# A change to a kernel

A Trainium2 kernel in Tile. Each change is traced through the code before it is run; then its result is given, and at the end why.

## The inputs

From the reference program:

~~~python
D_MODEL = 1024
BATCH = 1
SEQ = 256
DEPTH = 1
CHUNK = 64
Q_BLOCK = 128
HEAD_DIM = 64
D_MIX = D_MODEL
SB_HEADS = 8
SB_WIDTH = SB_HEADS * HEAD_DIM
RW_WIDTH = D_MIX - SB_WIDTH
RW_HEADS = RW_WIDTH // HEAD_DIM
DECAY_LORA = 64
AAA_LORA = 64
GATE_LORA = 128
RW_PROJ = 3 * RW_WIDTH + DECAY_LORA + AAA_LORA + GATE_LORA
PROJ_WIDTH = 3 * SB_WIDTH + RW_PROJ
D_FF = 2816
FFN_HALF = 0.5
RMS_EPS = 1e-6
LNX_EPS = 64e-5
GRID_W = 64
CTX_LEN = 256
EPS = 1e-6
N_HEADS = 8
HEAD_DIM_2 = D_MODEL // 16
QK_W = N_HEADS * 2 * HEAD_DIM_2
V_W = N_HEADS * 2 * HEAD_DIM_2
ATTN_SCALE = HEAD_DIM_2 ** -0.5
ROT_FREQS = HEAD_DIM_2 // 4
ROPE_BASE = 10000.0
LAMBDA_STD = 0.1
F_GROUPS = 4
F_GROUP_DIM = D_MODEL // 8
F_W = F_GROUPS * F_GROUP_DIM
Q_OFF = 0
K_OFF = Q_OFF + QK_W
V_OFF = K_OFF + QK_W
F_OFF = V_OFF + V_W
GA_OFF = F_OFF + F_W
GF_OFF = GA_OFF + D_MODEL
PROJ_W = GF_OFF + D_MODEL
N_GROUPS = 4
EXPERTS_PER_GROUP = 4
N_EXPERTS = N_GROUPS * EXPERTS_PER_GROUP
def setup_inputs(seed=0):
    out = dict(first_inputs(seed))
    for name, value in second_inputs(seed + 1).items():
        if name != "x":
            out[name + "_2"] = value
    return out
def setup_inputs(seed=0):
    import zlib
    import numpy as np
    out = dict(_drawn_inputs(seed))
    spreads = {}
    factors = {'sb_q_norm': 3.624,
     'sb_k_norm': 3.914,
     'rw_w2': 5.597,
     'rw_a0': 3.681,
     'rw_k_k': 4.615,
     'rw_k_a': 3.308,
     'rw_ln_w': 3.91,
     'rw_ln_b': 8.0,
     'norm_ffn2': 3.319,
     'b_mod_2': 3.524,
     'norm1_g_2': 8.0,
     'norm2_g_2': 6.545,
     'lam_q1_2': 64.0,
     'lam_k1_2': 64.0,
     'lam_q2_2': 5.192,
     'lam_k2_2': 4.702,
     'subln_g_2': 8.0,
     'b_router_group_2': 8.0,
     'b_router_expert_2': 8.0,
     'final_g_2': 8.106}
    for name, (base, spread) in spreads.items():
        noise = np.random.default_rng([zlib.crc32(name.encode()), seed]).standard_normal(out[name].shape)
        drawn = base * np.exp(spread * noise) if base else spread * noise
        out[name] = __import__('jax').numpy.asarray(drawn.astype(out[name].dtype))
    for name, factor in factors.items():
        out[name] = (out[name] * factor).astype(out[name].dtype)
    return out
~~~

## The kernel

This version passes the check below. Parts that the changes do not touch are left out, as marked.

~~~python
import itertools
import math
from contextlib import ExitStack
import numpy as np
import concourse.bass as bass
import concourse.tile as tile
from concourse import mybir
F32 = mybir.dt.float32
F32R = mybir.dt.float32r
I32 = mybir.dt.int32
AF = mybir.ActivationFunctionType
OP = mybir.AluOpType
AX = mybir.AxisListType
PSUM = bass.MemoryType.PSUM
T, D, FF = 256, 1024, 2816
EPS = 1e-6
KAP = math.exp(-0.5)
BIG = 1024.0
LAM_INIT = 0.8 - 0.6 * math.exp(0.0)
VEC = {}
_n = 0
for _k, _w in (("n1", 8), ("nm", 8), ("n2", 8), ("g1n", 8), ("g2n", 8), ("sbq", 1), ("sbk", 1),
# ... lines 23 to 26 left out
NV = _n
def constants():
# ... lines 29 to 64 left out
    for cc in (c1, c):
        off, parts, o = {}, [], 0
        for k, v in cc.items():
            v = np.asarray(v, np.float32)
            off[k] = (o, v.shape[1])
            o += v.shape[1]
            parts.append(v)
        out.append((np.ascontiguousarray(np.concatenate(parts, 1)), off))
    return out
(CST1, OFF1), (CST2, OFF2) = constants()
CFG = dict(
    w={"c": 21.4, "z": 6.45, "t": 3.54, "x": 0.93, "u": 0.77, "p": 1.74, "q": 5.56, "e": 7, "a": 3.58,
       "v": 0.58, "o": 2.14, "g": 16.23, "m0": 0.93, "m": 4.02, "ss": 1.8, "prep": 20, "nt": 27.85, "c2": 1.01,
       "od": 1.94, "gp": 8.5, "gb": 1.04, "vx": 0.63, "vu": 0.93, "ot": 2.37, "lo": 0.49, "lm": 1.64,
       "xv": 0.31, "tf": 3.04},
    hp=100, hot={"r": 100, "c": 50, "w": 100, "a": 50},
    nm=17, m1=4,
    order=("sssssssssssssssssssssssssssssssssrrssssPrrrrrrrsrrrrrVrrrrrrrrrrrvvvvvvvvvvvvrvrvrvrvGarvrvvrvarrvrr"
           "rrrrrabbrrrrrrrbmCWrrrrmmaammabbbamaababbabrrmmambbrrarrmmarrbrampmbbpppaambmpppppaabbcwwwwbmwwwwbmw"
           "wwwmmmmccwwwwrrmmcccwwCwWmmcrrccccrrmccrrrrrcmmcmmccrgggrmmrrrmcrrccccrrgrrccrrcmrrrrcmcgwrrcGcrrrcr"
           "ccrcrcgrmccrcccgccccwwccccccccccccwwwwwwwwwwwwwwwwwww"),
    raw=4, hi=3, fp=1, f0=(1, 0), mi=13, ri=5, hn=(9, 11),
    ffn={"4": 16, "2": 11, "1": 2, "m": 12},
    mid={"r4": 9, "r2": 6, "r1": 7, "rm": 16, "v4": 3, "s4": 6, "sm": 6, "gm": 4, "m2": 2, "mm": 2, "pm": 4, "cm": 4, "c1": 2},
    blk={"4": 9, "2": 5, "1": 7, "m": 25}, att={"4": 6, "2": 9},
    moe={"4": 4, "xe": 2, "oh": 2, "h": 3, "1": 2, "m": 16}, raws=(5, 4, 4))
class Stop(Exception):
    pass
def body(tc, I, out, dbg=None, stop=None, R=None):
    nc = tc.nc
    es = ExitStack()
    with es:
        try:
            _body(tc, nc, es, I, out, dbg or {}, stop, dict(CFG, **(R or {})))
        except Stop:
            pass
def _body(tc, nc, es, I, out, dbg, stop, R):
    pool = lambda name, bufs, **k: es.enter_context(tc.tile_pool(name=name, bufs=bufs, **k))
# ... lines 103 to 107 left out
    split = hs.enter_context(tc.tile_pool(name="split", bufs=1, reuse_waits="tile"))
    ph = ExitStack()
    es.enter_context(ph)
    PE, ACT, DVE, POOL = nc.tensor, nc.scalar, nc.vector, nc.gpsimd
    P = {"s": "", "tag": {"a": "s", "b": "s", "p": "r", "g": "r"}, "ps": 0, "n": 0, "n2": 0, "busy": False}
    gens, prio = {}, {}
    def phase(name):
        ph.close()
        P["pool"] = ph.enter_context(tc.tile_pool(name=name, bufs=1, reuse_waits="tile"))
        P["psum"] = ph.enter_context(tc.tile_pool(name="ps" + name, bufs=1, space=PSUM, reuse_waits="tile"))
        P["pairs"] = name == "mid"
        P["b"] = R[name]
        return P["pool"]
    def a4(name, dt=F32):
        return P["att"].tile([128, 1024], dt, name=name, tag="a4", bufs=R["att"]["4"])
    def a2(name, dt=F32):
        return P["att"].tile([128, 512], dt, name=name, tag="a2", bufs=R["att"]["2"])
    def alloc(kind, w, name, dt, tag=None):
        if kind == "2" and P.get("ffn2"):
            return a2(name, dt)
        t = (P["tag"].get(P["s"], P["s"]) if tag is None else tag) + kind
        if t not in P["b"]:
            t = kind
        return P["pool"].tile([128, w], dt, name=name, tag="k" + t, bufs=P["b"][t])
    def t4(name, dt=F32, tag=None):
        return alloc("4", 1024, name, dt, tag)
    def t2(name, dt=F32, tag=None):
        return alloc("2", 512, name, dt, tag)
    def t1(name, dt=F32, tag=None):
        return alloc("1", 256, name, dt, tag)
    def sm(name, w=16):
        assert w <= 32
        return alloc("m", 32, name, F32, None)[:, :w]
    def pa(name):
        t = pp.tile([128, 512], F32, name=name, tag="A", bufs=4)
        return t
    def pc(name, t):
        t = P["psum"].tile([128, 1024], F32, name=name, tag=t, bufs=1)
        return t
    def grab(keep=0):
        while len(P["free"]) <= keep:
            yield True
        return P["free"].pop()
    def pc2(name, t=None):
        if t is None:
            P["n2"] += 1
            t = "CD"[P["n2"] % 2]
        if P["pairs"]:
            t = pc(name, t)
            return [t[:, 0:512], t[:, 512:1024]]
        return [P["psum"].tile([128, 512], F32, name=name, tag=f"{t}{n}", bufs=1) for n in range(2)]
    def start(key, g, off=None):
        gens[key], prio[key] = g, None if off is None else tc.cur_priority + off
    def step(key, n=None):
        s0, p0 = P["s"], tc.cur_priority
        P["s"] = key
        if prio[key] is not None:
            tc.cur_priority = prio[key]
        run(gens[key], n)
        P["s"] = s0
        if prio[key] is not None:
            prio[key] = tc.cur_priority
            tc.cur_priority = p0
    def f32(ap):
        return ap.bitcast(F32)
    def dump(name, ap):
        if name in dbg:
            nc.gpsimd.dma_start(dbg[name], ap)
    def tables(name):
        tc.keep_in_program_order(ACT.preload_act_table_set(name + "_and_others"))
    def mark(name):
        if stop == name:
            raise Stop()
    mm = PE.matmul
    def mm3(o, l, r, first, last):
        mm(o, l[0], r[0], start=first, stop=False)
        mm(o, l[0], r[1], start=False, stop=False)
        mm(o, l[1], r[0], start=False, stop=last)
    nraw = [0]
    def raw_tile():
        return st.tile([128, 2048], F32, name="raw", tag="raw", bufs=R["raw"])
    def load_rows(src, k):
        n, i = R["raws"], nraw[0] % sum(R["raws"])
        if i < n[0]:
            raw = P["raw1"].tile([128, 2048], F32, name="rawa", tag="rawa", bufs=n[0])
        elif i < n[0] + n[1]:
            raw = raw_tile()
        else:
            raw = P["raw2"].tile([128, 2048], F32, name="rawb", tag="rawb", bufs=n[2])
        nraw[0] += 1
        nc.sync.dma_start(raw, src.rearrange("(p k) n -> p (k n)", k=k))
        return raw
    def load(src, nk, n, parts=1):
        raw = raw_tile()
        rv, sv = raw[:, :nk * n].rearrange("p (k n) -> p k n", k=nk), src.rearrange("(k p) n -> p k n", p=128)
        m = nk // parts
        for i in range(parts):
            nc.sync.dma_start(rv[:, m * i:m * i + m], sv[:, m * i:m * i + m])
        return raw
    def split_w(raw, i, sub=None, later=False):
        hi, lo = (split.tile([128, 1024], F32R, name=n, tag=n, bufs=R["hi"]) for n in ("hi", "lo"))
        r = raw[:, 1024 * i:1024 * i + 1024]
        with tc.high_priority(R["hp"] if P["ps"] else 1):
            ACT.activation(hi, r, AF.Copy)
            low = lambda: (sub or DVE).tensor_tensor(lo, r, f32(hi), op=OP.subtract)
            if not later:
                low()
        return hi, lo, low
    def picker(hl_, n):
        per = 1024 // n
        def w(k):
            s_ = slice(n * (k % per), n * (k % per) + n)
            return hl_[k // per][0][:, s_], hl_[k // per][1][:, s_]
        return w
    def chunk(src, nk, n):
        raw = load(src, nk, n)
        return picker([split_w(raw, i) for i in range(nk * n // 1024)], n)
    def cols(w, c0, n, k0=0, nk=8):
        return chunk(w[k0 * 128:(k0 + nk) * 128, c0:c0 + n], nk, n)
    def fm256(w, c0, h, l, nk=8, wk=None, ps=None):
        wk = wk() if wk else cols(w, c0, 256, 0, nk)
        ps = pa("pj") if ps is None else ps
        for f in range(2):
            for k in range(nk):
                wh, wl = wk(k)
                s_ = slice(128 * f, 128 * f + 128)
                mm3(ps[:, 256 * f:256 * f + 256], (wh[:, s_], wl[:, s_]), (h(k), l(k)), k == 0, k == nk - 1)
        return ps
# ... lines 236 to 240 left out
        ps = pa("pj")
# ... lines 242 to 250 left out
    def proj_tm_steps(w, c0, h, l, ps):
        for kh in range(2):
# ... lines 253 to 256 left out
            for k in range(4):
                K = 4 * kh + k
# ... lines 259 to 266 left out
    def wait(name):
        return -max(R["w"][name], 0.01)
    def follow(streams, order):
        late = []
        def advance(k):
            P["s"] = k
            p0, off = tc.cur_priority, R["hot"].get(k, 0)
            tc.cur_priority = p0 - off
            c = next(streams[k], None)
            tc.cur_priority += off
            return c is not True
        def retry():
            for k in dict.fromkeys(late):
                while k in late and advance(k):
                    late.remove(k)
        for k in order:
            if k.isupper():
                if k.lower() not in late:
                    advance(k.lower())
            elif k in late or not advance(k):
                late.append(k)
            elif late:
                retry()
# ... lines 290 to 298 left out
    def proj_tm(w, c0, h, l, ps, pre=None):
        for kh in range(2):
            wk = pre[kh]() if pre else cols(w, c0, 512, 4 * kh, 4)
            for k in range(4):
                K = 4 * kh + k
                wh, wl = wk(k)
                for b in range(2):
                    s = slice(128 * b, 128 * b + 128)
                    mm(ps[b], h(K)[:, s], wh, start=K == 0, stop=False)
                    mm(ps[b], h(K)[:, s], wl, start=False, stop=False)
                    mm(ps[b], l(K)[:, s], wh, start=False, stop=K == 7)
            yield
    def last3(wk, lh, ps, first, last):
        for b in range(len(ps)):
            for n in range(2):
                s_ = slice(512 * n, 512 * n + 512)
                for f in range(2):
                    wh, wl = wk(f)
                    mm3(ps[b][n], lh(f, b), (wh[:, s_], wl[:, s_]), first and f == 0, last and f == 1)
    def down256(w, j, lh, ps, first, last, by_block=False):
# ... lines 319 to 332 left out
    def yield_value(g):
        while True:
            try:
                next(g)
            except StopIteration as e:
                return e.value
    def run(g, n=None):
        k = 0
        while n is None or k < n:
            try:
                next(g)
            except StopIteration:
                return False
            k += 1
        return True
    c1 = cp.tile([128, CST1.shape[1]], F32, name="c1")
    vec = cp.tile([128, NV], F32, name="vec")
    C = lambda k: c1[:, OFF1[k][0]:OFF1[k][0] + OFF1[k][1]]
    V = lambda k, i=0, n=1: vec[:, VEC[k][0] + i:VEC[k][0] + i + n]
    x = []
    nc.sync.dma_start(vec, I["vecs"])
    for b in range(2):
        xb = cp.tile([128, D], F32, name=f"x{b}")
# ... lines 356 to 358 left out
    ones = cp.tile([128, 128], F32, name="ones")
    POOL.memset(ones, 1.0)
    ident = cp.tile([128, 128], F32, name="ident")
    POOL.affine_select(out=ident, in_=ones, pattern=[[1, 128]], compare_op=OP.is_equal, fill=0.0, base=0,
                       channel_multiplier=-1)
    H = [cp.tile([128, 1024], F32R, name=f"H{i}") for i in range(4)]
    K4 = [cp.tile([128, 1024], F32, name=f"K{i}") for i in range(4)]
    nhalf = cp.tile([128, 32], F32, name="nhalf")
    POOL.memset(nhalf, -0.5)
    nones = cp.tile([128, 128], F32, name="nones")
    POOL.memset(nones, -1.0)
    tt = DVE.tensor_tensor
    top, bot = slice(0, 64), slice(64, 128)
    halves = (top, bot)
    def rsqrt(o, ss, scale, eps, n):
        ms = sm("ms", n)
        DVE.tensor_scalar(ms, ss, scale, eps, op0=OP.mult, op1=OP.add)
        POOL.tensor_tensor(o, ms, nhalf[:, :n], op=OP.pow)
    def mean_square(o, xb, scratch):
        ss, ms = sm("ss", 2), sm("ms", 1)
        for n in range(2):
            s_ = slice(512 * n, 512 * n + 512)
            ACT.activation(scratch[:, s_], xb[:, s_], AF.Square, scale=1.0 / 32, accum_out=ss[:, n:n + 1])
        POOL.tensor_scalar(ms, ss[:, 0:1], EPS, ss[:, 1:2], op0=OP.add, op1=OP.add)
        POOL.tensor_tensor(o, ms, nhalf[:, :1], op=OP.pow)
    def normed(xs, name):
        res, rss = [], []
        for b in range(2):
            xn, rs = t4(name), sm("rs", 1)
            mean_square(rs, xs[b], xn)
            res.append(xn)
            rss.append(rs)
        for b in range(2):
            for n in range(2):
                s_ = slice(512 * n, 512 * n + 512)
                DVE.tensor_scalar(res[b][:, s_], xs[b][:, s_], rss[b], None, op0=OP.mult)
        return res
    def hl(name, tag=None):
        if tag == "H":
            h, l = H[0:2], H[2:4]
        else:
            h = [t4(name + "h", F32R, tag) for _ in range(2)]
            l = [t4(name + "l", F32R, tag) for _ in range(2)]
        v = lambda ts: (lambda k: ts[k // 4][:, 256 * (k % 4):256 * (k % 4) + 256])
        return v(h), v(l)
    def tslot(pss, k):
        return pss[(0, 2, 1, 3)[k % 4]][:, 256 * (k // 4):256 * (k // 4) + 256]
# ... lines 406 to 422 left out
    def split2(dh, dl, src):
        ACT.activation(dh, src, AF.Copy)
        tt(dl, src, f32(dh), op=OP.subtract)
# ... lines 426 to 429 left out
        part = lambda t, n: t[:, 512 * n:512 * n + 512]
        def square(b, n):
            ACT.activation(part(xn[b], n), part(xs[b], n), AF.Square, scale=1.0 / 32, accum_out=ss[b][:, n:n + 1])
        def rstd(b):
            ms = sm("ms", 1)
            POOL.tensor_scalar(ms, ss[b][:, 0:1], EPS, ss[b][:, 1:2], op0=OP.add, op1=OP.add)
            POOL.tensor_tensor(rs[b], ms, nhalf[:, :1], op=OP.pow)
        def scaled(b, n):
            DVE.tensor_scalar(part(xn[b], n), part(xs[b], n), rs[b], None, op0=OP.mult)
        def transposed(b):
            for k in range(8):
                PE.transpose(tslot(pss, k)[:, 128 * b:128 * b + 128], xn[b][:, 128 * k:128 * k + 128], ident)
        with tc.manual_schedule(engines={mybir.EngineType.Activation, mybir.EngineType.DVE, mybir.EngineType.Pool}):
# ... lines 443 to 464 left out
            def low(k):
                if bias is None:
                    DVE.scalar_tensor_tensor(l(k), tslot(pss, k), sc(k), f32(h(k)), op0=OP.mult, op1=OP.subtract)
                else:
                    tt(l(k), ts[k], f32(h(k)), op=OP.subtract)
# ... lines 470 to 486 left out
    def swiglu(xs, g, wg, wu, wd, pre=None):
# ... lines 488 to 495 left out
        acc = [pc2("acc") for _ in range(2)]
        nch = FF // 256
        pend = None
        def down(j, hT, order=False):
            s_ = lambda f, b: slice(256 * f + 128 * b, 256 * f + 128 * b + 128)
            down256(wd, j, lambda f, b: (hT[0][:, s_(f, b)], hT[1][:, s_(f, b)]), acc, j == 0, j == nch - 1, order)
# ... lines 502 to 517 left out
        def add(b, n):
            o = xs[b][:, 512 * n:512 * n + 512]
            DVE.scalar_tensor_tensor(o, acc[b][n], 0.5, o, op0=OP.mult, op1=OP.add)
        M["evac"] = add
        yield
    SC = cp.tile([128, 8, 32], F32, name="SC")
    def silu_c():
        POOL.memset(SC, 0.0)
        for r, nm in ((0, "c"), (1, "cc")):
            ACT.activation(SC[:, :, r], V(nm, 0, 8), AF.Silu)
    modF = cp.tile([128, 3, 4, 4, 2], F32, name="modF")
    sh2p, sc2p, n2p = (cp.tile([128, 8], F32, name=n) for n in ("sh2p", "sc2p", "n2p"))
# ... lines 530 to 534 left out
        tt(t, t, mrow[c], op=OP.add)
# ... lines 536 to 547 left out
    def mod_bcast(hl_, j):
        pg, q = pa("gbp"), slice(32 * j, 32 * j + 1)
        for n in range(2):
            mm(pg, onesr[q], hl_[n][q], start=n == 0, stop=n == 1, tile_position=(32 * j, 0))
        return pg
    w2i = I["w_in_2"]
    col = lambda t: (lambda k: t[:, k:k + 1])
    def modv(name, v, r, norm=None):
        t = cp.tile([128, 8], F32, name=name)
        src = modF[:, v // 2, :, 2 * (v % 2):2 * (v % 2) + 2, r].rearrange("p b j -> p j b")
        tv = t.rearrange("p (j b) -> p j b", j=2)
        if norm is None:
            DVE.tensor_copy(tv, src)
        else:
            DVE.tensor_scalar(tv, src, 1.0, None, op0=OP.add)
            tt(t, t, V(norm, 0, 8), op=OP.mult)
        mods[name] = t
    mod_src = lambda c, k: I["w_mod_2"][128 * k:128 * k + 128, 2048 * c:2048 * c + 2048]
    loaded, todo = {}, [(c, k) for c in range(3) for k in range(8)]
    def mod_load():
        c, k = todo.pop(0)
        loaded[c, k] = [(a4 if "att" in P else t4)("wm") for _ in range(2)]
        for n in range(2):
            nc.sync.dma_start(loaded[c, k][n], mod_src(c, k)[:, 1024 * n:1024 * n + 1024])
    def modulation():
        mrs = [cp.tile([128, 512], F32, name=f"modr{i}") for i in range(2)]
        for c in range(3):
            mr = mrs[c % 2]
            for kh in range(2):
                ps = pa("modp")
                for k in range(4 * kh, 4 * kh + 4):
                    wm = loaded.pop((c, k), None)
                    if wm is None:
                        todo.remove((c, k))
                        raw = st.tile([128, 2048], F32, name="raw", tag="raw", bufs=R["raw"])
# ... lines 583 to 640 left out
    def context_values(n):
        h, l = hl("", "H")
        ps = [pa("vcp") for _ in range(2)]
        yield from proj_tm_steps(w2i, 2048 + 512 * n, h, l, ps)
        for b in range(2):
            ACT.activation(K4[2 + b][:, 512 * n:512 * n + 512], ps[b], AF.Copy)
# ... lines 647 to 651 left out
    for i, _ in enumerate(swiglu(x, gain("n1"), I["ffn1_gate"], I["ffn1_up"], I["ffn1_down"], pre)):
        if i > 1 and i % 2 and len(loaded) < R["m1"]:
            mod_load()
    FIRST = (0, 256)
# ... lines 656 to 667 left out
    omu = cp.tile([128, 14], F32, name="omu")
    DVE.tensor_scalar(omu, V("mu", 0, 14), -1.0, 1.0, op0=OP.mult, op1=OP.add)
    def shift_mix(ps, xo, mu0):
        uom = [(ps[:, 256 * j:256 * j + 256], xo[:, 256 * j:256 * j + 256], mu0 + j) for j in range(2)]
        for u, o, m in uom:
            ACT.activation(o, u, AF.Copy, scale=omu[:, m:m + 1])
        for u, o, m in uom:
            DVE.scalar_tensor_tensor(o[:, 1:], u[:, 0:255], V("mu", m), o[:, 1:], op0=OP.mult, op1=OP.add)
    def done():
        M["h"] = M.get("h", 0) + 1
    def win256(c):
        return psq[c] if c in psq else (yield from fm256_steps(win, c, M["hT"], M["lT"]))
    def proj4(c0, mu0, name, xo=None):
        xo = xo or t4(name)
        for i in range(2):
            ps = yield from win256(c0 + 256 * i)
            shift_mix(ps, xo[:, 512 * i:512 * i + 512], mu0 + 2 * i)
        M[name] = xo
        done()
    def rwkv():
        hT, lT = M["hT"], M["lT"]
# ... lines 689 to 692 left out
        ps = yield from win256(3072)
# ... lines 694 to 731 left out
        DVE.tensor_tensor_scan(cs, E1, sw, 0.0, op0=OP.mult, op1=OP.add)
        tt(sw, cs, sw, op=OP.subtract)
# ... lines 734 to 739 left out
        tt(kk, kk, sq, op=OP.mult)
# ... lines 741 to 746 left out
        tt(kf, kf, xK, op=OP.mult)
        tt(av, kk, av, op=OP.mult)
# ... lines 749 to 759 left out
        LM = [[t4("LM") for _ in range(2)] for _ in range(2)]
# ... lines 761 to 781 left out
        A, TD = t1("A"), t1("TD")
# ... lines 783 to 789 left out
        Q = t2("Q")
# ... lines 791 to 798 left out
        X = t2("X")
# ... lines 800 to 806 left out
        def mm32(ps, l, r):
            for n in range(16):
                for g in range(4):
                    p_ = slice(32 * g, 32 * g + 32)
                    mm(ps[p_, 32 * n:32 * n + 32], l[p_, 32 * n:32 * n + 32], r[p_, 32 * n:32 * n + 32],
                       start=True, stop=True, tile_position=(32 * g, 32 * g))
        ps = pa("zp")
# ... lines 814 to 817 left out
        ps = pa("tp")
# ... lines 819 to 821 left out
        tt(T2, Tm, ps, op=OP.add)
        Tm = T2
        TT = t2("TT")
        DVE.transpose(TT, Tm)
        yield wait("t")
        TF = t4("TF")
        tf = TF.rearrange("p (n t) -> p n t", t=64)
        POOL.memset(TF, 0.0)
        Z = t2("Z")
# ... lines 831 to 854 left out
        XV = []
        for c in range(4):
# ... lines 857 to 863 left out
            X = t1("XV")
# ... lines 865 to 870 left out
        for c in range(4):
            X = XV[c]
# ... lines 873 to 892 left out
            if c < 3:
# ... lines 894 to 900 left out
                if c:
                    SP = t1("SP")
# ... lines 903 to 918 left out
            if c < 3:
                S = Sn
# ... lines 921 to 930 left out
    def side():
# ... lines 932 to 955 left out
        for i in range(2):
            B = t4("BKt")
# ... lines 958 to 1031 left out
        hT, lT = M["hT"], M["lT"]
# ... lines 1033 to 1072 left out
        def causal(t):
            for u in range(2):
                v = t[:, 384 * u:384 * u + 384].rearrange("p (n t) -> p n t", t=128)[:, 0:3:2, :]
                POOL.affine_select(out=v, in_=v, pattern=[[0, 2], [1, 128]], compare_op=OP.is_gt, fill=0.0, base=0,
                                   channel_multiplier=-1)
# ... lines 1078 to 1129 left out
    def rows_tm(w, h, l, ps, js=range(4)):
        for j in js:
            down256(w, j, lambda f, b: (h(2 * j + f)[:, 128 * b:128 * b + 128], l(2 * j + f)[:, 128 * b:128 * b + 128]),
                    ps, j == 0, j == 3, j == 3)
# ... lines 1134 to 1149 left out
        acc = M["acc"] = [None, None]
# ... lines 1151 to 1184 left out
    def mod_steps():
        yield wait("m0")
        for _ in range(R["nm"]):
            if next(gens["m"], True):
                break
            yield 0.95
            yield wait("m")
    with tc.manual_schedule(engines={mybir.EngineType.PE}):
# ... lines 1193 to 1196 left out
    acc = M["acc"]
# ... lines 1198 to 1206 left out
    P["att"] = att.enter_context(tc.tile_pool(name="att", bufs=1, side="right", reuse_waits="tile"))
    P["ffn2"] = True
    for i, _ in enumerate(swiglu(x, lambda k: V("n2", k), I["ffn2_gate"], I["ffn2_up"], I["ffn2_down"])):
# ... lines 1210 to 1226 left out
    DVE.tensor_reduce(l2, lpp, axis=AX.X, op=OP.add)
# ... lines 1228 to 1230 left out
    DVE.tensor_scalar(nl, nl, LAM_INIT, None, op0=OP.subtract)
    ps = pa("nlp")
    mm(ps[:, 0:1], ones[0:1, :], nl, start=True, stop=True)
    nlam = cp.tile([128, 1], F32, name="nlam")
# ... lines 1235 to 1239 left out
    def rope(ps, b, o, scale):
        cosb = C2("cos")[:, 64 * b:64 * b + 64][:, None, :].to_broadcast([128, 8, 64])
        sv = C2("sin")[:, 64 * b:64 * b + 64].rearrange("p (a r f) -> p a r f", a=2, r=2)
        pv = ps.rearrange("p (h a r f) -> p h a r f", h=8, a=2, r=2)
        t = a2("ropet")
        tv = t.rearrange("p (h a r f) -> p h a r f", h=8, a=2, r=2)
        for r in range(2):
            tt(tv[:, :, :, r, :], pv[:, :, :, 1 - r, :], sv[:, :, r, :][:, None].to_broadcast([128, 8, 2, 16]), op=OP.mult)
        tt(o.rearrange("p (h d) -> p h d", h=8), ps.rearrange("p (h d) -> p h d", h=8), cosb, op=OP.mult)
        tt(o, o, t, op=OP.add)
# ... lines 1250 to 1252 left out
        def tr(ro):
            q = a4("qk2T")
            for jj in range(2):
                pt = pa("qkt")
                for j in range(2):
                    for b in range(2):
                        PE.transpose(pt[:, 256 * j + 128 * b:256 * j + 128 * b + 128],
                                     ro[b][:, 256 * jj + 128 * j:256 * jj + 128 * j + 128], ident)
                ACT.activation(q[:, 512 * jj:512 * jj + 512], pt, AF.Copy, scale=scale)
            dst.append(q)
# ... lines 1263 to 1275 left out
    def v_proj():
        Vl.extend([a4("Vl") for _ in range(2)])
        for n in range(2):
            ps = pc2("vlp")
            yield from proj_tm(w2i, 2048 + 512 * n, hT, lT, ps)
            for b in range(2):
                ACT.activation(Vl[b][:, 512 * n:512 * n + 512], ps[b], AF.Copy)
# ... lines 1283 to 1295 left out
    def side_bank():
        side_n[0] += 1
        return P["psum"].tile([128, 512], F32, name="pj", tag=f"D{side_n[0] % 2}", bufs=1)
# ... lines 1299 to 1337 left out
        def norm(n):
            for b in range(2):
                rs = sm("rs8", 4)
                rsqrt(rs, ss8[b][:, 4 * n:4 * n + 4], 1.0 / 128, EPS, 4)
                hv = heads[b][:, 512 * n:512 * n + 512].rearrange("p (h d) -> p h d", h=4)
                tt(hv, hv, rs[:, :, None].to_broadcast([128, 4, 128]), op=OP.mult)
        def turn(n):
            ps = [side_bank() for _ in range(2)]
            for b in range(2):
                for k in range(4):
                    o = 256 * (k // 2) + 128 * b
                    PE.transpose(ps[k % 2][:, o:o + 128], heads[b][:, 512 * n + 128 * k:512 * n + 128 * k + 128], ident)
            h_, l_ = t4("aTh", F32R), t4("aTl", F32R)
            for k in range(4):
                src, o = ps[k % 2][:, 256 * (k // 2):256 * (k // 2) + 256], slice(256 * k, 256 * k + 256)
                ACT.activation(h_[:, o], src, AF.Copy, scale=sub)
                DVE.scalar_tensor_tensor(l_[:, o], src, sub, f32(h_[:, o]), op0=OP.mult, op1=OP.subtract)
            aT_.append((h_, l_))
# ... lines 1356 to 1378 left out
    def fourier():
# ... lines 1380 to 1383 left out
        AB = [t4("AB") for _ in range(2)]
        for b in range(2):
            for gg in range(2):
                ps = pa("fft")
                for g in range(2):
                    G = 2 * gg + g
# ... lines 1390 to 1393 left out
        for gg in range(2):
            ps = pa("fft2")
            for g in range(2):
                G = 2 * gg + g
# ... lines 1398 to 1416 left out
    def gate_a(i):
        ACT.activation(sga[i // 2][:, 512 * (i % 2):512 * (i % 2) + 512],
                       fm256(w2i, 3584 + 256 * i, hT, lT, ps=side_bank()), AF.Tanh, scale=0.5)
    sc2, sh2 = mods["sc2"], mods["sh2"]
    wr, rbias = cp.tile([128, 8, 20], F32, name="wr"), cp.tile([128, 20], F32, name="rbias")
    ltr = cp.tile([128, 256], F32R, name="ltr")
    def router():
        nc.sync.dma_start(wr[:, :, 0:4], I["w_router_group_2"].rearrange("(k p) n -> p k n", p=128))
        nc.sync.dma_start(wr[:, :, 4:20], I["w_router_expert_2"].rearrange("(k p) n -> p k n", p=128))
        nc.sync.dma_start(rbias, rows("rb"))
        nc.sync.dma_start(n2p.rearrange("p (h j) -> p h j", h=2),
                          bass.AP(tensor=I["n2row"].tensor, offset=I["n2row"].offset, ap=[[4, 128], [512, 2], [1, 4]]))
        DVE.tensor_copy(ltr[:, 0:128], C("lt"))
# ... lines 1430 to 1432 left out
        tt(shw, wr, b8(sh2), op=OP.mult)
        DVE.tensor_reduce(shs, shw.rearrange("p k n -> p n k"), axis=AX.X, op=OP.add)
        tt(wr, wr, b8(sc2), op=OP.mult)
        ps = pa("rbp")
# ... lines 1437 to 1451 left out
    P["raw1"] = es.enter_context(tc.tile_pool(name="raw1", bufs=1, side="right", reuse_waits="tile"))
    g1b, g2b = K4[1], K4[3]
    part = lambda t, n: t[:, 512 * n:512 * n + 512]
    for n in range(2):
        ACT.activation(part(g1b, n), mod_bcast(mhl[0], n), AF.Copy)
        ACT.activation(part(g2b, n), mod_bcast(mhl[1], 2 + n), AF.Copy)
    aTh, aTl = (lambda k, n=n: aT_[k // 4][n][:, 256 * (k % 4):256 * (k % 4) + 256] for n in range(2))
    yh, yl = hl("y2", "H")
    for i in range(4):
        pA = fm256(I["w_attn_out_2"], 256 * i, aTh, aTl)
        s_ = slice(512 * (i % 2), 512 * (i % 2) + 512)
        ya = t2("ya")
        gated(ya, sga[i // 2][:, s_], pA)
        tt(ya, ya, yF[i // 2][:, s_], op=OP.add)
        for f in range(2):
            k, yf = 2 * i + f, ya[:, 256 * f:256 * f + 256]
            ACT.activation(yh(k), yf, AF.Copy, scale=0.5)
            DVE.scalar_tensor_tensor(yl(k), yf, 0.5, f32(yh(k)), op0=OP.mult, op1=OP.subtract)
    acc = [pc2("acc") for _ in range(2)]
    rows_tm(I["w_out_2"], yh, yl, acc)
    L, rsx = cp.tile([128, 2, 20], F32, name="L"), cp.tile([128, 2], F32, name="rsx")
    xnh, xnl, xT = H[0:2], H[2:4], [t4("xT") for _ in range(2)]
    pl = pa("lgp")
    route = tc.manual_schedule(engines={mybir.EngineType.DVE, mybir.EngineType.Activation})
    route.__enter__()
    def x_add(b):
        ss, ms = sm("ss", 2), sm("ms", 1)
        for n in range(2):
            t, o = t2("mixt"), part(x[b], n)
            tt(t, acc[b][n], part(g1b, n), op=OP.mult)
            tt(o, o, t, op=OP.add)
            ACT.activation(t, o, AF.Square, scale=1.0 / 32, accum_out=ss[:, n:n + 1])
        POOL.tensor_scalar(ms, ss[:, 0:1], EPS, ss[:, 1:2], op0=OP.add, op1=OP.add)
        POOL.tensor_tensor(rsx[:, b:b + 1], ms, nhalf[:, :1], op=OP.pow)
        dump(f"x4_{b}", x[b])
    def x_turn(b):
        for kh in range(2):
            ps = pa("trp")
            for k in range(4):
                o = 512 * kh + 128 * k
                PE.transpose(ps[:, 128 * k:128 * k + 128], x[b][:, o:o + 128], ident)
            if b:
                DVE.tensor_copy(part(xT[b], kh), ps)
            else:
                ACT.activation(part(xT[b], kh), ps, AF.Copy)
    rows4 = lambda t: t.rearrange("p (h q j) -> p h j q", h=2, j=4)
    tiles4 = lambda t: t.rearrange("p (h j q) -> p h j q", h=2, j=4)
    def x_high(b):
        for h in range(2):
            ACT.activation(tiles4(xnh[b])[:, h], rows4(x[b])[:, h], AF.Copy, scale=rsx[:, b:b + 1])
    def x_low(b):
        for h in range(2):
            DVE.scalar_tensor_tensor(tiles4(xnl[b])[:, h], rows4(x[b])[:, h], rsx[:, b:b + 1], tiles4(f32(xnh[b]))[:, h],
                                     op0=OP.mult, op1=OP.subtract)
    def logits(b):
        for k in range(8):
            mm(pl[:, 32 * b:32 * b + 20], xT[b][:, 128 * k:128 * k + 128], wr[:, k, :], start=k == 0, stop=k == 7)
    rk, sel = cp.tile([128, 2, 5, 4], F32, name="rk"), cp.tile([128, 2, 4], F32, name="sel")
    m16 = cp.tile([128, 2, 16], F32R, name="m16")
# ... lines 1511 to 1517 left out
        tt(gt, vj, vi, op=OP.is_gt)
        tt(eq, vj, vi, op=OP.is_equal)
        tt(eq, eq, tri, op=OP.mult)
        tt(gt, gt, eq, op=OP.add)
# ... lines 1522 to 1538 left out
    P["raw2"] = hs.enter_context(tc.tile_pool(name="raw2", bufs=1, reuse_waits="tile"))
    mp = phase("moe")
    def s3(name, n=4):
        return sm(name, 2 * n).rearrange("p (b n) -> p b n", b=2)
# ... lines 1543 to 1545 left out
    big = lambda name, dt=F32: mp.tile([128, 2, 16], dt, name=name, tag=name, bufs=1)
# ... lines 1547 to 1549 left out
    mm(pr[:, 16:32], ltr[:, 0:128], m16[:, 1, :], start=False, stop=True)
    oh = [alloc("oh", 1024, "oh", F32R, "") for _ in range(2)]
    def one_hot(b, e0, n):
        tt(oh[b].rearrange("p (e s) -> p e s", e=16)[:, e0:e0 + n],
           C("iota")[:, None, 0:64].to_broadcast([128, n, 64]),
           pr[:, 16 * b + e0:16 * b + e0 + n, None].to_broadcast([128, n, 64]), op=OP.is_equal)
# ... lines 1556 to 1560 left out
    def fold(v, name, op, r=None):
        a, r = sm(name + "a", 4), sm(name + "f", 2) if r is None else r
        av = a.rearrange("p (b n) -> p b n", b=2)
        pt_(av, v[:, :, 0:2], v[:, :, 2:4], op=op)
        pt_(r[:, :, None], av[:, :, 0:1], av[:, :, 1:2], op=op)
        return r
    def chosen(v, name):
        a, r = big(name + "a"), s3(name)
        a = by4(a)
        pt_(a, v, g4(sel), op=OP.mult)
        pt_(a[:, :, 0:2], a[:, :, 0:2], a[:, :, 2:4], op=OP.add)
        pt_(r, a[:, :, 0], a[:, :, 1], op=OP.add)
        return r
    gl = L[:, :, 0:4]
    leg, rke = chosen(by4(L[:, :, 4:20]), "leg"), chosen(rk[:, :, 1:5], "rke")
    e1_, e2_ = s3("e1"), s3("e2")
    for i, e in enumerate((e1_, e2_)):
        POOL.tensor_scalar(e, rke, float(i), None, op0=OP.is_equal)
    ed, tg, td = sm("ed", 10), s3("tg"), s3("td")
# ... lines 1580 to 1597 left out
    ghl = mp.tile([128, 2, 2, 4], F32R, name="ghl", tag="ghl", bufs=1)
    POOL.tensor_copy(ghl[:, :, 0], gates)
    pt_(ghl[:, :, 1], gates, f32(ghl[:, :, 0]), op=OP.subtract)
    gov, ov, ovs = big("gov"), big("ov"), sm("ovs", 2)
    POOL.tensor_scalar(ov, pr16, 64.0 - BIG, None, op0=OP.is_ge)
    pt_(ov, ov, f32(m16), op=OP.mult)
    pt_(by4(gov), by4(ov), e4(gates), op=OP.mult)
    fg = K4[2]
    nc.gpsimd.dma_start(fg, bass.AP(tensor=I["final_g_2"].tensor, offset=I["final_g_2"].offset, ap=[[0, 128], [1, D]]))
    gsl = sm("gsl", 8)
    novi = mp.tile([1, 1], I32, name="novi", tag="novi", bufs=1)
    xe, hps, yaccs, hTs, backs = {}, {}, {}, {}, {}
    experts = (I["w_exp_gate_2"], I["w_exp_up_2"], I["w_exp_down_2"])
    def gather(p):
        t = alloc("xe", 2048, "xe", F32, "")
        for u in range(2):
            xe[p + u] = lambda k, u=u: t[:, 256 * k + 128 * u:256 * k + 128 * u + 128]
        for k in range(8):
            if k % 2 == 0:
                ps = pa("gat")
            o, s_ = ps[:, 256 * (k % 2):256 * (k % 2) + 256], slice(128 * k, 128 * k + 128)
            for i, w in enumerate((xnh, xnl)):
                for b in range(2):
                    mm(o, w[b][:, s_], oh[b][:, 128 * p:128 * p + 256], start=i + b == 0, stop=i + b == 2)
            DVE.tensor_scalar(t[:, 256 * k:256 * k + 256], o, sc2p[:, k:k + 1], sh2p[:, k:k + 1], op0=OP.mult, op1=OP.add)
            if p == 0 and k in (1, 3):
                one_hot(k // 2, 4, 12)
    def places():
        ps = pa("gsl")
        for p in range(8):
            o = ps[:, 4 * p:4 * p + 4].rearrange("p (h i) -> p h i", h=2)
            for b in range(2):
                mm(o, oh[b][:, 128 * p:128 * p + 128], ghl[:, b, :, 2 * (p % 2):2 * (p % 2) + 2], start=b == 0, stop=b == 1)
        v = ps[:, 0:32].rearrange("p (q h i) -> p q h i", h=2, i=2)
        for u, s_ in enumerate(halves):
            DVE.tensor_copy(gsl[s_], v[s_, :, 0, u])
            tt(gsl[s_], gsl[s_], v[s_, :, 1, u], op=OP.add)
        DVE.tensor_reduce(ovs, ov, axis=AX.X, op=OP.add)
# ... lines 1636 to 1639 left out
    def back(p):
        t = backs[p] = t1("back", F32R)
        ps = pa("oht")
        for b in range(2):
            PE.transpose(ps[:, 128 * b:128 * b + 128], f32(oh[b][:, 128 * p:128 * p + 128]), ident)
        DVE.tensor_copy(t, ps[:, 0:256])
    def pair_mm(o, l, r, first, last):
        for u in range(2):
            mm(o[halves[u]], l[:, 64 * u:64 * u + 64], r[u], start=first, stop=last, tile_position=(0, 64 * u))
    def product(p, w, ps):
        for h in range(2):
            raw = [load_rows(w[2 * p + u][512 * h:512 * h + 512], 4) for u in range(2)]
            for j in range(4):
                k = 4 * h + j
                pair_mm(ps, xe[p](k), [r[:, 512 * j:512 * j + 512] for r in raw], k == 0, k == 7)
    def gate(p):
        ps = pa("pg")
        product(p, experts[0], ps)
        hps[p] = alloc("h", 512, "hp", F32, "")
        ACT.activation(hps[p], ps, AF.Silu)
    def up(p):
        ps = pa("pu")
        product(p, experts[1], ps)
        DVE.scalar_tensor_tensor(hps[p], ps, gsl[:, p:p + 1], hps[p], op0=OP.mult, op1=OP.mult)
    def hidden_T(hp, t):
        ps = pa("eT")
        for f in range(4):
            o = 256 * (f // 2) + f % 2
            PE.transpose(ps[:, 128 * f:128 * f + 128], hp[:, o:256 * (f // 2) + 256:2], ident)
        ACT.activation(t, ps, AF.Copy)
        return t
    def down(p):
        yaccs[p] = pc2("yacc")
        raws = []
        for j in range(2):
            raws.append([load_rows(experts[2][2 * p + u][256 * j:256 * j + 256], 2) for u in range(2)])
        steps = [(f, n) for f in range(4) for n in range(2)]
        if p == 7:
            steps.sort(key=lambda v: v[1])
        for f, n in steps:
            o = 1024 * (f % 2) + 512 * n
            pair_mm(yaccs[p][n], hTs[p][:, 128 * f:128 * f + 128], [r[:, o:o + 512] for r in raws[f // 2]], f == 0, f == 3)
    def scatter(p):
        yf, yh_, yl_ = t4("yf"), t4("yh", F32R), t4("yl", F32R)
        for n in range(2):
            tt(part(yf, n), yaccs[p][n], part(g2b, n), op=OP.mult)
            ACT.activation(part(yh_, n), part(yf, n), AF.Copy)
            tt(part(yl_, n), part(yf, n), f32(part(yh_, n)), op=OP.subtract)
        def add():
            for n in range(2):
                for b in range(2):
                    r, ps = backs[p][:, 128 * b:128 * b + 128], pa("scat")
                    mm(ps, r, part(yh_, n), start=True, stop=False)
                    mm(ps, r, part(yl_, n), start=False, stop=True)
                    tt(part(x[b], n), part(x[b], n), ps, op=OP.add)
        return add
    def overflow():
        nov = nc.values_load(novi, min_val=0, max_val=512)
        with tc.If(nov > 0):
            xo = []
            for b in range(2):
                t, xT = t4("yf"), t4("yh")
                tt(t, f32(xnh[b]), f32(xnl[b]), op=OP.add)
                for k in range(8):
                    ps = pa("gat")
                    PE.transpose(ps[:, 0:128], t[:, 128 * k:128 * k + 128], ident)
                    DVE.tensor_scalar(xT[:, 128 * k:128 * k + 128], ps[:, 0:128], sc2p[:, k:k + 1], sh2p[:, k:k + 1],
                                      op0=OP.mult, op1=OP.add)
                xo.append(xT)
            acc = [pc2("yacc") for _ in range(2)]
            for e in range(16):
                hp, hT = t4("hp"), t4("hT")
                hp, hT = ([part(t, b) for b in range(2)] for t in (hp, hT))
                for w in range(2):
                    ps = [pa("pg") for _ in range(2)]
                    for h in range(2):
                        raw = load_rows(experts[w][e][512 * h:512 * h + 512], 4)
                        for j in range(4):
                            k = 4 * h + j
                            for b in range(2):
                                mm(ps[b], xo[b][:, 128 * k:128 * k + 128], raw[:, 512 * j:512 * j + 512], start=k == 0,
                                   stop=k == 7)
                    for b in range(2):
                        if w:
                            DVE.scalar_tensor_tensor(hp[b], ps[b], gov[:, b, e:e + 1], hp[b], op0=OP.mult, op1=OP.mult)
                        else:
                            ACT.activation(hp[b], ps[b], AF.Silu)
                for b in range(2):
                    hidden_T(hp[b], hT[b])
                for j in range(2):
                    raw = load_rows(experts[2][e][256 * j:256 * j + 256], 2)
                    for i in range(2):
                        f = 2 * j + i
                        for b in range(2):
                            for n in range(2):
                                o = 1024 * i + 512 * n
                                mm(acc[b][n], hT[b][:, 128 * f:128 * f + 128], raw[:, o:o + 512], start=e == 0 and f == 0,
                                   stop=e == 15 and f == 3)
            for b in range(2):
                t = t4("yf")
                for n in range(2):
                    tt(part(t, n), acc[b][n], part(g2b, n), op=OP.mult)
                    tt(part(x[b], n), part(x[b], n), part(t, n), op=OP.add)
    gather(0)
    route.__exit__(None, None, None)
    with tc.manual_schedule(engines={mybir.EngineType.PE}):
        add = None
        for p in range(8):
            gate(p)
            if p:
                down(p - 1)
                add = scatter(p - 1)
            else:
                places()
            up(p)
            if p % 2 and p < 7:
                gather(p + 1)
            back(p)
            if add:
                add()
            hTs[p] = hidden_T(hps[p], alloc("h", 512, "hT", F32, ""))
            if p == 6:
                overflow()
        down(7)
        scatter(7)()
    xn, sq = [t4("xn") for _ in range(2)], t4("sq")
    rs, ss = [sm("rs", 1) for _ in range(2)], [sm("ss", 2) for _ in range(2)]
    for n in range(2):
        for b in range(2):
            ACT.activation(part(sq, n), part(x[b], n), AF.Square, scale=1.0 / 32, accum_out=ss[b][:, n:n + 1])
            if not (b and n):
                tt(part(xn[b], n), part(x[b], n), part(fg, n), op=OP.mult)
    for b in range(2):
        ms = sm("ms", 1)
        POOL.tensor_scalar(ms, ss[b][:, 0:1], EPS, ss[b][:, 1:2], op0=OP.add, op1=OP.add)
        POOL.tensor_tensor(rs[b], ms, nhalf[:, :1], op=OP.pow)
    for b in range(2):
        for n in range(2):
            o = part(xn[b], n)
            if b and n:
                DVE.scalar_tensor_tensor(o, part(x[b], n), rs[b], part(fg, n), op0=OP.mult, op1=OP.mult)
            elif n:
                DVE.tensor_scalar(o, o, rs[b], None, op0=OP.mult)
            else:
                ACT.activation(o, o, AF.Copy, scale=rs[b])
            (nc.sync if n else nc.scalar).dma_start(out[0, 128 * b:128 * b + 128, 512 * n:512 * n + 512], o)
def arrays_of(inputs):
    a = {k: np.ascontiguousarray(np.asarray(v)) for k, v in inputs.items()}
# ... lines 1788 to 1809 left out
def kernel(**inputs):
# ... lines 1811 to 1815 left out
    for name, a in arrays_of(inputs).items():
        arrays[f"in_{name}_dram"] = a
        args[name] = nc.dram_tensor(f"in_{name}_dram", a.shape, mybir.dt.from_np(a.dtype), kind="ExternalInput").ap()
    out = nc.dram_tensor("out_0_dram", (1, T, D), F32, kind="ExternalOutput").ap()
    with _tile.TileContext(nc) as tc:
        body(tc, args, out)
    r = _run(nc, [arrays], core_ids=[0])
    return r.results[0]["out_0_dram"]
~~~

## The check

Each version is built for the chip and then run in the instruction-level simulator with its race detector on. The run must end, and the outputs must be finite and agree with the reference within bounds. A version can fail by a data race, a semaphore race, a deadlock, NaN or inf, wrong values, a read of memory that it has not written, or a refusal by the build. The simulator fills memory that was never written with NaN and refuses most reads of bytes that still belong to an earlier tile. Tile gives a tile its slot at its first write; tiles of one tag take their slots in the order in which the code first writes them, while other ready work may be reordered; a deadlock over slots is found when the kernel is built.

## Change 1, to the kernel above

~~~diff
--- before.py
+++ after.py
@@ -87,7 +87,7 @@
     ffn={"4": 16, "2": 11, "1": 2, "m": 12},
     mid={"r4": 9, "r2": 6, "r1": 7, "rm": 16, "v4": 3, "s4": 6, "sm": 6, "gm": 4, "m2": 2, "mm": 2, "pm": 4, "cm": 4, "c1": 2},
     blk={"4": 9, "2": 5, "1": 7, "m": 25}, att={"4": 6, "2": 9},
-    moe={"4": 4, "xe": 2, "oh": 2, "h": 3, "1": 2, "m": 16}, raws=(5, 4, 4))
+    moe={"4": 3, "f": 1, "xe": 2, "oh": 2, "h": 3, "1": 2, "m": 16}, raws=(5, 4, 4))
 class Stop(Exception):
     pass
 def body(tc, I, out, dbg=None, stop=None, R=None):
@@ -1646,20 +1646,24 @@
     def pair_mm(o, l, r, first, last):
         for u in range(2):
             mm(o[halves[u]], l[:, 64 * u:64 * u + 64], r[u], start=first, stop=last, tile_position=(0, 64 * u))
-    def product(p, w, ps):
-        for h in range(2):
-            raw = [load_rows(w[2 * p + u][512 * h:512 * h + 512], 4) for u in range(2)]
+    ahead = {}
+    def fetch(p, i):
+        n = 512 if i < 2 else 256
+        return [[load_rows(experts[i][2 * p + u][n * h:n * h + n], n // 128) for u in range(2)] for h in range(2)]
+    def product(p, i, ps):
+        raws = ahead.pop((p, i), None) or fetch(p, i)
+        for h, raw in enumerate(raws):
             for j in range(4):
                 k = 4 * h + j
                 pair_mm(ps, xe[p](k), [r[:, 512 * j:512 * j + 512] for r in raw], k == 0, k == 7)
     def gate(p):
         ps = pa("pg")
-        product(p, experts[0], ps)
+        product(p, 0, ps)
         hps[p] = alloc("h", 512, "hp", F32, "")
         ACT.activation(hps[p], ps, AF.Silu)
     def up(p):
         ps = pa("pu")
-        product(p, experts[1], ps)
+        product(p, 1, ps)
         DVE.scalar_tensor_tensor(hps[p], ps, gsl[:, p:p + 1], hps[p], op0=OP.mult, op1=OP.mult)
     def hidden_T(hp, t):
         ps = pa("eT")
@@ -1670,9 +1674,7 @@
         return t
     def down(p):
         yaccs[p] = pc2("yacc")
-        raws = []
-        for j in range(2):
-            raws.append([load_rows(experts[2][2 * p + u][256 * j:256 * j + 256], 2) for u in range(2)])
+        raws = ahead.pop((p, 2), None) or fetch(p, 2)
         steps = [(f, n) for f in range(4) for n in range(2)]
         if p == 7:
             steps.sort(key=lambda v: v[1])
@@ -1694,9 +1696,12 @@
                     tt(part(x[b], n), part(x[b], n), ps, op=OP.add)
         return add
     def overflow():
+        def some(w, k, i, n):
+            t = alloc("f", 1024, "few", F32, "")
+            nc.sync.dma_start(t.rearrange("p (k n) -> p k n", k=n), w.rearrange("(p k) n -> p k n", k=k)[:, i:i + n])
+            return t
         nov = nc.values_load(novi, min_val=0, max_val=512)
         with tc.If(nov > 0):
-            xo = []
             for b in range(2):
                 t, xT = t4("yf"), t4("yh")
                 tt(t, f32(xnh[b]), f32(xnl[b]), op=OP.add)
@@ -1705,40 +1710,27 @@
                     PE.transpose(ps[:, 0:128], t[:, 128 * k:128 * k + 128], ident)
                     DVE.tensor_scalar(xT[:, 128 * k:128 * k + 128], ps[:, 0:128], sc2p[:, k:k + 1], sh2p[:, k:k + 1],
                                       op0=OP.mult, op1=OP.add)
-                xo.append(xT)
-            acc = [pc2("yacc") for _ in range(2)]
-            for e in range(16):
-                hp, hT = t4("hp"), t4("hT")
-                hp, hT = ([part(t, b) for b in range(2)] for t in (hp, hT))
-                for w in range(2):
-                    ps = [pa("pg") for _ in range(2)]
-                    for h in range(2):
-                        raw = load_rows(experts[w][e][512 * h:512 * h + 512], 4)
-                        for j in range(4):
-                            k = 4 * h + j
-                            for b in range(2):
-                                mm(ps[b], xo[b][:, 128 * k:128 * k + 128], raw[:, 512 * j:512 * j + 512], start=k == 0,
-                                   stop=k == 7)
-                    for b in range(2):
-                        if w:
-                            DVE.scalar_tensor_tensor(hp[b], ps[b], gov[:, b, e:e + 1], hp[b], op0=OP.mult, op1=OP.mult)
+                acc = pc2("yacc")
+                for e in range(16):
+                    hp = alloc("h", 512, "hp", F32, "")
+                    for i in range(2):
+                        ps = pa("pg")
+                        for k in range(8):
+                            if k % 2 == 0:
+                                raw = some(experts[i][e][512 * (k // 4):512 * (k // 4) + 512], 4, k % 4, 2)
+                            mm(ps, xT[:, 128 * k:128 * k + 128], part(raw, k % 2), start=k == 0, stop=k == 7)
+                        if i:
+                            DVE.scalar_tensor_tensor(hp, ps, gov[:, b, e:e + 1], hp, op0=OP.mult, op1=OP.mult)
                         else:
-                            ACT.activation(hp[b], ps[b], AF.Silu)
-                for b in range(2):
-                    hidden_T(hp[b], hT[b])
-                for j in range(2):
-                    raw = load_rows(experts[2][e][256 * j:256 * j + 256], 2)
-                    for i in range(2):
-                        f = 2 * j + i
-                        for b in range(2):
-                            for n in range(2):
-                                o = 1024 * i + 512 * n
-                                mm(acc[b][n], hT[b][:, 128 * f:128 * f + 128], raw[:, o:o + 512], start=e == 0 and f == 0,
-                                   stop=e == 15 and f == 3)
-            for b in range(2):
+                            ACT.activation(hp, ps, AF.Silu)
+                    hT = hidden_T(hp, alloc("h", 512, "hT", F32, ""))
+                    for f in range(4):
+                        raw = some(experts[2][e][256 * (f // 2):256 * (f // 2) + 256], 2, f % 2, 1)
+                        for n in range(2):
+                            mm(acc[n], hT[:, 128 * f:128 * f + 128], part(raw, n), start=e + f == 0, stop=e == 15 and f == 3)
                 t = t4("yf")
                 for n in range(2):
-                    tt(part(t, n), acc[b][n], part(g2b, n), op=OP.mult)
+                    tt(part(t, n), acc[n], part(g2b, n), op=OP.mult)
                     tt(part(x[b], n), part(x[b], n), part(t, n), op=OP.add)
     gather(0)
     route.__exit__(None, None, None)
@@ -1759,6 +1751,7 @@
                 add()
             hTs[p] = hidden_T(hps[p], alloc("h", 512, "hT", F32, ""))
             if p == 6:
+                ahead.update({k: fetch(*k) for k in ((7, 0), (6, 2), (7, 1))})
                 overflow()
         down(7)
         scatter(7)()
~~~

### Trace

1. The hunks, in order.
- CFG `moe`: tag "4" goes from 4 slots to 3. A new tag "f" has 1 slot of [128,1024] fp32.
- `product` takes an index `i`. New `ahead` dict and `fetch(p, i)`, which makes four raw tiles of [128,2048] through `load_rows` (tags rawa, raw, rawb with 5, 4, 4 slots).
- `gate` and `up` pass 0 and 1.
- `down` takes its raws from `ahead` or `fetch(p, 2)`.
- `overflow`: new loader `some` into tag "kf". The loop nest becomes b outer, e inner. `hp` and `hT` move to tag "kh" (3 slots). `acc` is one `pc2` pair per b. No `load_rows` remains inside the `If`.
- Main loop at p == 6: twelve loads for (7,0), (6,2), (7,1) are traced before `overflow()`.

2. Does `fetch` load the same rows? For i < 2, n = 512, rows `512*h:512*h+512`, k = 4, as in the old `product`. For i = 2, n = 256, k = 2, as in the old `down`. The index order is `[h][u]`, which `raws[f // 2]` and `enumerate(raws)` expect. All four loads now precede the matmuls, with four tiles live out of 13. The values are unchanged.

3. Are the prefetched keys all consumed? At p = 7, `gate(7)` pops (7,0), `down(6)` pops (6,2) and `up(7)` pops (7,1). `down(7)` fetches fresh. The load order stays gate, down, up.

4. Do twelve prefetched tiles fit the ring across the `If`? `load_rows` is called in the printed code only in this phase, so `nraw` starts at 0. p = 0 makes 8 loads and p = 1..6 make 12 each, 80 in all. The prefetch is loads 80..91, with indices mod 13 equal to 2,3,4 (rawa), 5..8 (raw), 9..12 (rawb), 0 (rawa).
- That is 4 of 5 rawa, 4 of 4 raw and 4 of 4 rawb.
- The earlier holders are loads 67..78, read by `up(5)`, `gate(6)`, `down(5)` and `up(6)`, all traced before the `If`.
- Load 79 holds the fifth rawa slot and is read by `up(6)`.
- The `If` body asks for no raw slot now, since `some` uses "kf".
- `down(7)` makes loads 92..95, indices 1..4, all rawa. Load 92 takes 79's slot. Loads 93..95 wait on 80..82, read by `gate(7)`, which is earlier on PE.

No cycle forms in the raw tags. Whether `front` or other omitted code also holds a "raw" tile is not printed.

5. Tag "k4" with 3 slots, outside the `If`. `xT = [t4("xT") ...]` is allocated before `phase("moe")`, in another pool. `scatter(p)` holds `yf`, `yh_` and `yl_`, exactly 3.
- `yf` of scatter(p) needs the slot of `yf` of scatter(p-1), whose last reader is the `yl_` subtraction.
- `yh_` and `yl_` need slots read by `add()` of p-1. That `add` is traced in the previous trip, before `down(p)` on PE.
- The tail allocates `xn[0]`, `xn[1]` and `sq`, 3 tiles, behind scatter(7). `sq` is written first, takes a slot freed by scatter(7), and `xn[0]`, `xn[1]` take the other two once the `scat` matmuls finish.

Three slots are enough here.

6. Tag "k4" inside the `If`. On entry scatter(5) and its `add` are finished in trace order, so nothing is live. For b = 0, `t` is read by eight transposes and dies, `xT` lives through e = 15, and the final `t4("yf")` makes at most three. For b = 1, `t` and `xT` follow in freed slots. The count never passes 3.

7. Tag "kh" with 3 slots. At p == 6 the line `hTs[p] = hidden_T(hps[p], alloc("h", ...))` leaves `hTs[6]` live across the `If`, since `down(6)` reads it after. `hps[6]` is dead after its transposes, and `hTs[5]` after `down(5)`. So one slot is pinned and two are free.
- e = 0: `hp` takes a free slot at the Silu write. `hT` takes the other at the ACT copy.
- e = 1: `hp` needs a slot. `hp` of e = 0 was last read by the four transposes, so it is free. `hT` of e = 1 needs the slot of `hT` of e = 0, read by the eight down matmuls of e = 0, earlier on PE.
- e = 15 and the turn to b = 1 repeat this.

Does a strict rotation land on the pinned slot? The scheduler allocates from a free pool, and the pinned slot is not in it. Two slots therefore carry the alternation. After the `If`, `hps[7]` and `hTs[7]` use the same two.

8. Tag "kf" with 1 slot. Each `some` tile is written by one DMA and read by two matmuls. The next DMA waits for their release. PE is in program order, and the matmuls wait on their own DMA, on the writes of `xT` or `hT`, and on a PSUM slot. This is serial but has no cycle. `alloc("f", 1024, "few", F32, "")` gives t = "f", which is a key of `moe`.

9. Are the indices in `some` right? Gate and up: w is [512,512], viewed "(p k) n -> p k n" with k = 4, sliced `[:, i:i+2]` with i = k % 4 equal to 0 or 2. The destination is [128,2,512], all 1024 columns.
- k = 0 reads `part(raw, 0)`, row 4p+0. k = 1 reads row 4p+1.
- k = 2 reloads with i = 2, so k = 2 and 3 read rows 4p+2 and 4p+3.
- k = 7 uses h = 1, row 512+4p+3, matching the old `raw[:, 512*j:]` with j = 3.

Down: w is [256,1024], k = 2, i = f % 2, n = 1, destination [128,1,1024]. `part(raw, n)` equals the old offset `1024*i + 512*n`. The DMA is on `nc.sync`, fp32 to fp32, with a contiguous last dim and partitions on dim 0, so it is legal.

10. PSUM groups. `acc = pc2("yacc")` gives two full-bank tiles. `start=e + f == 0` parses as (e+f) == 0 and is set for each n on its own bank. The Trainium skill's "PSUM — Partial Sum Buffer" page says a first matmul clears the written bits only in its own bank, so the `pg` and `eT` groups in tag "A" banks leave `acc` alone. `pc2` alternates C and D: b = 0 takes one pair and b = 1 the other, as before. `yaccs[5]` is dead by then and `yaccs[6]` comes after. In tag "A", `pg` for i = 0, `pg` for i = 1 and `eT` are each consumed before four more are asked for.

11. Who writes the new reads? `hp` is written whole by Silu at i = 0 before the `scalar_tensor_tensor` at i = 1, which has one PSUM input. `hT` is written whole by the ACT copy. `gov[:, b, e:e+1]` is unchanged. The matmul operands `xT`, `hT` and `raw` are all F32 in SBUF.

12. Space. "k4" loses 4096 bytes per partition and "kf" adds 4096. "kh" stays at 3 × 2048. The net change is zero.

13. Removed waits. The old `load_rows` calls in the `If` advanced `nraw` by 96 and tied the block to raw releases. Those waits go with the tiles. The prefetch DMAs write tiles before the `If` that are read after it, and these are ordinary tile dependencies with no access inside the block. `values_load(novi)` is as before. Part of `places`, which writes `novi`, is left out.

14. Weighing. No index, value, space or operand fault was found. The remaining risk is a slot deadlock at build. The tightest spot is "kh" inside the `If` with `hTs[6]` pinned, closed by `hp` dying at the transposes in `hidden_T` before the next Silu write, so two free slots suffice. Next come the twelve raw tiles held across the block, closed by `some` using "kf" only. The version is expected to pass, with a deadlock as the main alternative.

Verdict before the run: it passes the check (chance of passing: 72 in 100).

### Result

The version deadlocked.

~~~text
DeadlockException: Deadlock detected!
Tile hp_10030 (needed by I-10000, BassTileConditionalBlock from kernel.py::1704) is waiting for a slot of tag 'kh' of pool 'moe' (bufs=3); only 1 of that tag's slots is held (by hT_9955), but this control-flow block can't start until as many are free as its body uses.
Tile rawa_12085 (needed by I-12086, InstDMACopy from kernel.py::198) is waiting for a slot of tag 'rawa' (without tag= or offset=, a tile's tag is its name) of pool 'raw1' (bufs=5); all of that tag's slots are held by rawa_12083, rawa_9962, rawa_9964, rawa_9966, rawa_9984.
If the tiles on a line above must be live at the same time, raise bufs= for their tag or give some of them another tag.
  line 1813, in kernel: with _tile.TileContext(nc) as tc:
~~~

## Trying a fix

The first line says that the conditional block waits for tag 'kh': of 3 slots only hT_9955 is held, likely `hTs[6]`, which `down(6)` reads after the block. The block starts only when as many slots are free as its body uses. Its body alternates `hp` and `hT` through "h"; with 2 free and a wait all the same, it counts all 3, although two could carry the data. PE cannot reach `down(6)` before the block, so neither moves. The 'rawa' line follows from that: four held tiles are likely prefetches for `gate(7)`, behind the block. Moving "h" into the `If` set this off. The body needs a tag wholly free at its entry. "k4" is: `scatter(5)` and its `add()` precede it. A larger "h" could be used up likewise.

~~~diff
--- before.py
+++ after.py
@@ -1713,5 +1713,6 @@
                 acc = pc2("yacc")
                 for e in range(16):
-                    hp = alloc("h", 512, "hp", F32, "")
+                    hh = t4("hp")
+                    hp, hT = part(hh, 0), part(hh, 1)
                     for i in range(2):
                         ps = pa("pg")
@@ -1724,5 +1725,5 @@
                         else:
                             ACT.activation(hp, ps, AF.Silu)
-                    hT = hidden_T(hp, alloc("h", 512, "hT", F32, ""))
+                    hidden_T(hp, hT)
                     for f in range(4):
                         raw = some(experts[2][e][256 * (f // 2):256 * (f // 2) + 256], 2, f % 2, 1)
~~~

The body no longer asks for 'kh', so `hTs[6]` may stay across it. In "k4" it keeps `xT` and at most two successive `hp` tiles, or `t` beside them in freed slots: 3 of 3, all free at entry. The halves of one tile have separate columns, and no space is added. The prefetched raw tiles then drain at `gate(7)`. The risk left is another tag that the block counts, or a holder of "k4" in left-out lines. Chance of passing: 85 in 100.

The patched version passed the check.

The patched version passed at build and in the simulator; it was not run on a chip. The patch cures the fault, with "4" still at 3. It gives up separate slots for `hp` and `hT`. A separate tag would also do, given space. "four held tiles are likely prefetches for `gate(7)`" is false: 9962, 9964 and 9966 fit loads 80 to 82, but 9984 fits load 91, which `up(7)` reads. The forecast's "then drain at `gate(7)`" errs likewise.

## Why change 1 failed

The deciding rule comes from the message: a control-flow block whose tiles of a tag are all first written in its body starts only once as many slots of that tag are free as its body uses. That use can exceed the peak of live tiles, as it did here. Before the change the body's hidden tiles came from `t4`, a tag with no tile live across the block. Its four slots, which the old body filled with two `xo` tiles, `hp` and `hT`, could all be free at entry.

On a chip. The build stops while the instructions are being ordered, so no program exists and nothing reaches a chip.

The trace in hindsight. Step 7 found the pinned `hTs[6]` and closed it with "Two slots therefore carry the alternation." It took the peak of live tiles for the block's need, as if tiles inside an `If` found their slots one at a time in straight-line code. Step 14 repeated this as "two free slots suffice".

Two printed facts called for a closer look. The body cycled 2 × 16 × 2 = 64 tiles through the three slots of `kh`, and that tag had a tile written before `overflow()` whose reader, `down(6)`, is traced after it.

Step 6 gave the ground that the repair needed: nothing of `k4` is live on entry. The patched version passed with three `k4` slots. The load counts of step 4 recount correctly and fit the `rawa` ids. No second fault appeared.

To carry over. When a change gives tiles inside a `tc.If` body a different tag, or makes a tile of a tag that the body uses live across the block, check whether any tile of that tag is written before the block and read after it. A body that cycles many tiles through the tag should be counted as needing all its slots free at entry, not only its peak of live tiles.
